# A change to a kernel

A Trainium2 kernel in Tile. Each change is traced through the code before it is run; then its result is given, and at the end why.

## The inputs

From the reference program:

~~~python
D_MODEL = 1024
BATCH = 1
SEQ = 512
DEPTH = 2
DEC_BATCH = 8
DEC_SEQ = 4
PAST_LEN = 2048
PAGE_SIZE = 128
N_MIXERS = 2
N_DELTA_LAYERS = (DEPTH + 1) // 2
N_SWA_LAYERS = DEPTH // 2
DN_QK_HEADS = 8
DN_V_HEADS = 16
DN_V_PER_QK = DN_V_HEADS // DN_QK_HEADS
DN_HEAD_K = 128
DN_HEAD_V = 128
DN_KEY_DIM = DN_QK_HEADS * DN_HEAD_K
DN_VAL_DIM = DN_V_HEADS * DN_HEAD_V
DN_CONV_DIM = 2 * DN_KEY_DIM + DN_VAL_DIM
DN_CONV = 4
DN_CHUNK = 64
DN_IN_DIM = DN_CONV_DIM + DN_VAL_DIM + 2 * DN_V_HEADS
SWA_HEADS = 16
SWA_KV_HEADS = 4
SWA_GROUPS = SWA_HEADS // SWA_KV_HEADS
SWA_HEAD_DIM = 64
SWA_QKV_DIM = (SWA_HEADS + 2 * SWA_KV_HEADS) * SWA_HEAD_DIM
SWA_SCALE = SWA_HEAD_DIM ** -0.5
WINDOW = 128
D_FF = -(-8 * D_MODEL // (3 * 256)) * 256
RMS_EPS = 1e-6
L2_EPS = 1e-6
kernel_name = "hybrid_gdn_swa_sink_alibi_step"
_drawn_inputs = setup_inputs
def setup_inputs(seed: int = 0) -> dict:
    key = jax.random.key(seed)
    ks = jax.random.split(key, 26)
    f32 = jnp.float32
    nrm = lambda k, shape, scale: jax.random.normal(k, shape, f32) * scale
    NA, NB = N_DELTA_LAYERS, N_SWA_LAYERS
    cache_rows = min(WINDOW, PAST_LEN)
    dt = jnp.exp(jax.random.uniform(ks[13], (NA, DN_V_HEADS), f32, math.log(1e-3), math.log(1e-1)))
    return {
        "x_prompt": nrm(ks[0], (BATCH, SEQ, D_MODEL), 1.0),
        "x_sample": nrm(ks[1], (DEC_BATCH, DEC_SEQ, D_MODEL), 1.0),
        "state_conv": nrm(ks[2], (NA, DEC_BATCH, DN_CONV - 1, DN_CONV_DIM), 1.0),
        "state_delta": nrm(ks[3], (NA, DEC_BATCH, DN_V_HEADS, DN_HEAD_K, DN_HEAD_V), 0.5),
        "cache_k": nrm(ks[4], (NB, DEC_BATCH, cache_rows, SWA_KV_HEADS, SWA_HEAD_DIM), 1.0),
        "cache_v": nrm(ks[5], (NB, DEC_BATCH, cache_rows, SWA_KV_HEADS, SWA_HEAD_DIM), 1.0),
        "norm_mix": 1.0 + nrm(ks[6], (DEPTH, D_MODEL), 0.05),
        "norm_ffn": 1.0 + nrm(ks[7], (DEPTH, D_MODEL), 0.05),
        "norm_final": 1.0 + nrm(ks[8], (D_MODEL,), 0.05),
        "dn_w_in": nrm(ks[9], (NA, D_MODEL, DN_IN_DIM), D_MODEL ** -0.5),
        "dn_conv_w": nrm(ks[10], (NA, DN_CONV, DN_CONV_DIM), DN_CONV ** -0.5),
        "dn_a_log": jnp.log(jax.random.uniform(ks[11], (NA, DN_V_HEADS), f32, 1.0, 16.0)),
        "dn_dt_bias": dt + jnp.log(-jnp.expm1(-dt)),
        "dn_norm_w": 1.0 + nrm(ks[12], (NA, DN_HEAD_V), 0.05),
        "dn_w_out": nrm(ks[14], (NA, DN_VAL_DIM, D_MODEL), DN_VAL_DIM ** -0.5),
        "swa_w_qkv": nrm(ks[15], (NB, D_MODEL, SWA_QKV_DIM), D_MODEL ** -0.5),
        "swa_b_qkv": nrm(ks[16], (NB, SWA_QKV_DIM), 0.02),
        "swa_sinks": nrm(ks[17], (NB, SWA_HEADS), 1.0),
        "swa_w_o": nrm(ks[18], (NB, SWA_HEADS * SWA_HEAD_DIM, D_MODEL), (SWA_HEADS * SWA_HEAD_DIM) ** -0.5),
        "swa_b_o": nrm(ks[19], (NB, D_MODEL), 0.02),
        "ffn_w_gu": nrm(ks[20], (DEPTH, D_MODEL, 2 * D_FF), D_MODEL ** -0.5),
        "ffn_w_down": nrm(ks[21], (DEPTH, D_FF, D_MODEL), D_FF ** -0.5),
    }
def setup_inputs(seed=0):
    import zlib
    import numpy as np
    out = dict(_drawn_inputs(seed))
    spreads = {}
    factors = {'swa_b_qkv': 2.82, 'swa_sinks': 3.278, 'swa_b_o': 3.445}
    for name, (base, spread) in spreads.items():
        noise = np.random.default_rng([zlib.crc32(name.encode()), seed]).standard_normal(out[name].shape)
        drawn = base * np.exp(spread * noise) if base else spread * noise
        out[name] = __import__('jax').numpy.asarray(drawn.astype(out[name].dtype))
    for name, factor in factors.items():
        out[name] = (out[name] * factor).astype(out[name].dtype)
    return out
~~~

## The kernel

This version passes the check below. Parts that the changes do not touch are left out, as marked.

~~~python
from contextlib import ExitStack
import numpy as np
import concourse.bass as bass
import concourse.tile as tile
from concourse import mybir
from concourse._compat import with_exitstack
F32 = mybir.dt.float32
F32R = mybir.dt.float32r
BF16 = mybir.dt.bfloat16
AF = mybir.ActivationFunctionType
ALU = mybir.AluOpType
P = 128
SEQ = 512
NB = 8
NT = 4
TOK = SEQ + NB * NT
CUT = 256
HALVES = ((0, CUT), (CUT, TOK))
DM = 1024
KD = DM // P
DFF = 2816
KF = DFF // P
NCH = SEQ // P
CONVW = 3 + SEQ + NB * (3 + NT)
YW = CONVW - 3
YS = 3 + SEQ
EPS = 1e-6
PREB = 2
KQB = 3
ACC, PT = 2, 2
QB = 6
WRAW, WHI = 3, 3
PLAN = ("ba kq0 rn gt t0 p0 v0 s0 m0 kq1 v1 c0 t1 p1 z0 kq2 o0 s1 m1 v2 p2 "
        "c1 t2 z1 o1 kq3 s2 m2 v3 t3 c2 z2 p3 z3 o2 s3 m3 c3 wa wb o3")
PLAN_A = "kv q0 q3 a0 q1 a1 q2 a3 q5 q4 a2 s0 q6 q7 a7 s1 a6 a4 a5 w0 w1"
NEG = -1.0e30
def _layout(fields):
    out, off = {}, 0
    for name, n in fields:
        out[name] = (off, n)
        off += n
    return out, off
PAR, PAR_N = _layout([
# ... lines 44 to 46 left out
KON, KON_N = _layout([
    ("ident", 128), ("delta", 8), ("selba", 32), ("selS", 32), ("selJ", 2), ("partk", 1), ("partu", 1), ("slopes", 4),
])
KG, KG_N = _layout([
    ("maskp", 256), ("masks", 256), ("utri", 128), ("utris", 128), ("onesb", 128), ("sel", 5),
])
KA, KA_N = _layout([("rel", 256), ("rels", 160)])
def hw(f):
    return HALVES[f][1] - HALVES[f][0]
def hc(f):
    return slice(*HALVES[f])
SLOPES = [float(np.float32(2.0 ** (-8.0 * (i + 1) / 16))) for i in range(16)]
# ... lines 59 to 65 left out
):
    nc = tc.nc
    PS = bass.MemoryType.PSUM
    PE, DVE, ACT, POOL = nc.tensor, nc.vector, nc.scalar, nc.gpsimd
    cpool = ctx.enter_context(tc.tile_pool(name="cpool", bufs=1))
    wpool = ctx.enter_context(tc.tile_pool(name="wpool", bufs=2))
    hpool = ctx.enter_context(tc.tile_pool(name="hpool", bufs=1))
    tpool = ctx.enter_context(tc.tile_pool(name="tpool", bufs=2))
    pools = {}
    def psum_pools(stack, **bufs):
        for tag, n in bufs.items():
            pools[tag] = stack.enter_context(tc.tile_pool(name=f"ps_{tag}", bufs=n, space=PS))
    dpool = ctx.enter_context(tc.tile_pool(name="dpool", bufs=2, space=bass.MemoryType.DRAM))
    def bank(tag, name):
        return pools[tag].tile([P, 512], F32, tag=tag, name=name)
    def tmp(tag, name):
        return tpool.tile([P, CONVW + 5], F32, tag=tag, name=name, bufs=3 if tag == "y" else PREB)
    par = cpool.tile([P, PAR_N], F32, name="par")
    kon = cpool.tile([P, KON_N], F32, name="kon")
    ones = cpool.tile([P, P], F32, name="ones")
    DVE.memset(ones, 1.0)
    mhalf = cpool.tile([P, 17], F32, name="mhalf")
    DVE.memset(mhalf, -0.5)
    ACT.activation(cpool.tile([P, 1], F32, name="warm"), ones[:, 0:1], AF.Exp)
    nc.sync.dma_start(par, par_d)
    def pc(name, i=0, n=1):
        o = PAR[name][0]
        return par[:, o + i:o + i + n]
    def kc(name):
        o, w = KON[name]
        return kon[:, o:o + w]
    ident = kc("ident")
    def load_w(src, n, name):
        raw = wpool.tile([P, 512], F32, tag="wraw", name=f"wr_{name}", bufs=WRAW)
        nc.sync.dma_start(raw[:, :n], src)
        return raw
    def split_w(raw, o, n, name):
        hi = wpool.tile([P, 512], F32R, tag="whi", name=f"wh_{name}", bufs=WHI)
        ACT.copy(hi[:, :n], raw[:, o:o + n])
        lo = wpool.tile([P, 512], F32R, tag="wlo", name=f"wl_{name}", bufs=WHI)
        DVE.tensor_tensor(lo[:, :n], raw[:, o:o + n], hi[:, :n], ALU.subtract)
        return hi, lo
    fillers = []
# ... lines 109 to 118 left out
        def run(f, k0, nj, hi, lo, only=None):
            for j in range(nj) if only is None else (only,):
                xh, xl = rhs(k0 + j)
                if fillers and j % 2 == 0:
                    fillers.pop(0)()
                sl = slice(j * m, (j + 1) * m)
                for wi, (wt, xt) in enumerate(((hi, xh), (hi, xl), (lo, xh))):
                    PE.matmul(
                        ps[f][:m, :hw(f)], lhsT=wt[:, sl], rhs=xt[:, hc(f)],
                        start=(k0 + j == 0 and wi == 0), stop=(k0 + j == total - 1 and wi == 2),
                    )
        def split(p):
            if early is not None:
                return early.pop(0)
            k0, nj, raw, o, nm = p
            return (k0, nj, *split_w(raw, o, nj * m, nm))
# ... lines 135 to 146 left out
    def halves(ps, *aps):
        for f in range(2):
            yield (ps[f][:, :hw(f)], *(ap[:, hc(f)] for ap in aps))
    h_hi, h_lo = {}, {}
    st = {}
    def norm_sq(idx, kt, xt):
        if kt == 0:
            st["ss"] = (tmp("y", "ss0")[:, :TOK] if idx == 0 else ss1) if idx < 2 else npool.tile([P, TOK], F32, tag="ss", name=f"ss{idx}")
            ACT.activation(st["ss"], xt, AF.Square)
        else:
            sq = tmp("pre", f"sq{idx}_{kt}")
            ACT.activation(sq[:, :TOK], xt, AF.Square)
            DVE.tensor_tensor(st["ss"], st["ss"], sq[:, :TOK], ALU.add)
    def norm_split(idx, kt, xt):
        hi = hpool.tile([P, TOK], F32R, tag=f"hh{kt}", name=f"hh{idx}_{kt}")
        lo = hpool.tile([P, TOK], F32R, tag=f"hl{kt}", name=f"hl{idx}_{kt}")
        nw = pc("norm", idx * 8 + kt)
        ACT.activation(hi, xt, AF.Identity, scale=nw)
        DVE.scalar_tensor_tensor(lo, xt, nw, hi, ALU.mult, ALU.subtract)
        h_hi[kt], h_lo[kt] = hi, lo
    def norm_feed(idx, kt, xt):
        norm_split(idx, kt, xt)
        norm_sq(idx, kt, xt)
    def rsqrt_col(out, v, n):
        POOL.tensor_tensor(out, v, mhalf[:, :n], ALU.pow)
    def rstd_rows(sums, idx, pool, ctag, rtag, dg, r=None, fs=(0, 1)):
# ... lines 173 to 180 left out
        v = pool.tile([P, n], F32, tag="nv", name=f"nv{idx}_{fs[0]}")
        DVE.tensor_scalar(v, pcol[:, 0:n], 1.0 / DM, EPS, ALU.mult, ALU.add)
        y = pool.tile([P, n], F32, tag="ny", name=f"ny{idx}_{fs[0]}")
# ... lines 184 to 196 left out
    def norm_rstd(idx, ctag="pt", rtag="sc"):
        dg = npool.tile([P, 6, P], F32, tag="ndg", name=f"ndg{idx}")
        r = npool.tile([P, TOK], F32, tag="rstd", name=f"rstd{idx}")
        return rstd_rows([st["ss"]], idx, npool, ctag, rtag, dg, r)
    def hrhs(k):
        return h_hi[k], h_lo[k]
    ogsc = dpool.tile([KD, P, TOK], F32, tag="ogsc", name="ogsc", bufs=1)
    nc.scalar.dma_start(kon, kon_d)
    with ExitStack() as gctx:
        psum_pools(gctx, acc=3, t=2, c=2, v=1)
        with tc.tile_pool(name="x0", bufs=1) as npool:
# ... lines 208 to 210 left out
            for kt in range(KD):
                xt = npool.tile([P, TOK], F32, name=f"x0_{kt}")
# ... lines 213 to 217 left out
        def renorm(tiles, rstd0):
            for kt, hn in enumerate(tiles):
                (nc.sync if kt % 2 else nc.scalar).dma_start(hn, xT[:, kt, :])
                (DVE if kt % 2 else POOL).tensor_tensor(hn, hn, rstd0, ALU.mult)
            for kt, hn in enumerate(tiles):
                hi = hpool.tile([P, TOK], F32R, tag=f"hh{kt}", name=f"hh0n_{kt}")
                lo = hpool.tile([P, TOK], F32R, tag=f"hl{kt}", name=f"hl0n_{kt}")
                ACT.mul(hi, hn, pc("norm", kt))
                DVE.scalar_tensor_tensor(lo, hn, pc("norm", kt), hi, ALU.mult, ALU.subtract)
                h_hi[kt], h_lo[kt] = hi, lo
        xsc = [dpool.tile([KD, P, TOK], F32, tag=f"xsc{i}", name=f"xsc{i}", bufs=1) for i in range(3)]
        def w_out_pass(i, ops):
            k0, n = ((0, 8), (8, 4), (12, 4))[i]
            for m in range(KD):
                xt = tmp("y", f"xr{i}_{m}")[:, :TOK]
                nc.sync.dma_start(xt, xsc[i - 1][m] if i else xT[:, m, :])
                ps = dense(w_out[m][:, k0 * P:(k0 + n) * P], f"wo{i}_{m}", lambda k: ops[k], [n])
                for p, xi in halves(ps, xt):
                    DVE.tensor_tensor(xi, p, xi, ALU.add)
                nc.sync.dma_start(xsc[i][m], xt)
                if i == 2:
                    norm_feed(1, m, xt)
        def w_out_first():
            ops = []
            for kt in range(KD):
                og = tmp("y", f"ogl{kt}")[:, :TOK]
                nc.sync.dma_start(og, ogsc[kt])
                hi = hpool.tile([P, TOK], F32R, tag=f"hh{kt}", name=f"oh{kt}")
                lo = hpool.tile([P, TOK], F32R, tag=f"hl{kt}", name=f"ol{kt}")
                ACT.copy(hi, og)
                DVE.tensor_tensor(lo, og, hi, ALU.subtract)
                ops.append((hi, lo))
            w_out_pass(0, ops)
        ops, ss1 = gdn(gctx, tc, locals())
        w_out_pass(2, ops)
    npool = ctx.enter_context(tc.tile_pool(name="npool", bufs=1))
    xpool = ctx.enter_context(tc.tile_pool(name="xpool", bufs=1))
    x = [xpool.tile([P, TOK], F32, name=f"x{kt}") for kt in range(KD)]
    def ffn(layer, nidx):
        with ExitStack() as fctx:
            psum_pools(fctx, sc=2, pt=1, acc=5)
            apool = fctx.enter_context(tc.tile_pool(name=f"apool{layer}", bufs=1))
# ... lines 260 to 264 left out
            for i in range(KF):
# ... lines 266 to 276 left out
                hi = apool.tile([P, TOK], F32R, name=f"ah{layer}_{i}")
                lo = apool.tile([P, TOK], F32R, name=f"al{layer}_{i}")
# ... lines 279 to 292 left out
    def finish(src, ah, al):
        m = KD - 1
        wh, wl = [], []
        for i, k in enumerate(range(0, KF, 4)):
            n = min(4, KF - k) * P
            raw = load_w(src[:, k * P:k * P + n], n, f"wdl{i}")
            wh.append(hpool.tile([P, TOK], F32R, tag=f"hh{i}", name=f"wdlh{i}"))
            wl.append(hpool.tile([P, TOK], F32R, tag=f"hl{i}", name=f"wdll{i}"))
# ... lines 301 to 303 left out
        for f in range(2):
# ... lines 305 to 310 left out
            with tc.high_priority():
# ... lines 312 to 314 left out
                dg = npool.tile([P, 6, P], F32, tag="ndg", name=f"ndg4_{f}")
# ... lines 316 to 332 left out
def gdn(ctx, tc, env):
    nc, PE, DVE, ACT, POOL = (env[k] for k in ("nc", "PE", "DVE", "ACT", "POOL"))
    tmp, bank, dense, halves = (env[k] for k in ("tmp", "bank", "dense", "halves"))
    pc, kc, ident, ones, hrhs, rsqrt_col = (env[k] for k in ("pc", "kc", "ident", "ones", "hrhs", "rsqrt_col"))
    fillers = env["fillers"]
    dpool, ogsc = env["dpool"], env["ogsc"]
    w_in, w_ba, sconv, sdelta = env["w_in"], env["w_ba"], env["sconv"], env["sdelta"]
    cs_out, sp_out, ss_out, kg_d = env["cs_out"], env["sp_out"], env["ss_out"], env["kg_d"]
    c1 = ctx.enter_context(tc.tile_pool(name="g1", bufs=1))
    maskp = c1.tile([P, 256], BF16, name="maskp")
    masks = c1.tile([P, 256], BF16, name="masks")
    sel = c1.tile([68, 5], F32R, name="sel")
    identr = c1.tile([P, P], BF16, name="identr")
    dnw = c1.tile([P, 1], F32, name="dnw")
    DVE.tensor_scalar(dnw, pc("dnw"), 0.5, None, ALU.mult)
    delta = kc("delta")
    N = 68
    col = {}
    def newcol(name, n=N):
        col[name] = c1.tile([P, n], F32, name=f"c_{name}")
        return col[name]
    p2 = ctx.enter_context(tc.tile_pool(name="g2", bufs=2))
    def big(tag, name, bufs, dt=F32, rows=P):
        return p2.tile([rows, 1024], dt, tag=tag, name=name, bufs=bufs)
    rstd0 = env["rstd_rows"](
        [env["st"]["ss"]], 0, p2, "v", "t", big("sub", "ndg0", 3).rearrange("p (a b) -> p a b", b=P)[:, :6],
        p2.tile([P, TOK], F32, tag="z", name="rstd0", bufs=4))
    def proj_ba():
        ps = dense(w_ba, "wba", hrhs, [8], m=32, kouter=True, early=env["w_ba0"])
        baT = p2.tile([P, TOK], F32, tag="z", name="baT", bufs=4)[:32]
        for p, o in halves(ps, baT):
            ACT.copy(o, p[:32])
        return baT
    def gates(baT):
        kg = p2.tile([P, 16, P], F32, tag="BA", name="kg", bufs=4).rearrange("p a b -> p (a b)")
        nc.scalar.dma_start(kg[:, :KG_N], kg_d)
        def kgc(name):
            o, w = KG[name]
            return kg[:, o:o + w]
        packs = []
        def small(n):
            if not packs or packs[-1][1] + n > 512:
                t = p2.tile([P, 4, P], F32, tag="Vb", name=f"gk{len(packs)}", bufs=6)
                packs.append([t.rearrange("p a b -> p (a b)"), 0])
            t, o = packs[-1]
            packs[-1][1] = o + n
            return t[:, o:o + n]
        ACT.copy(maskp, kgc("maskp"))
# ... lines 381 to 393 left out
        X = small(2 * N)
# ... lines 395 to 411 left out
        s2 = small(2 * N)
# ... lines 413 to 438 left out
        G = newcol("G")
        DVE.tensor_copy(G, gp[:, 0:N])
        GL = small(N)
# ... lines 442 to 449 left out
        DVE.tensor_scalar(newcol("bh"), beta, 0.5, None, ALU.mult)
    def conv_silu(m, slot, cso, scst, emit, r=None):
        ps = dense(w_in[m], f"win{m}", hrhs, [8])
        pre = tmp("pre", f"pre{m}")
# ... lines 454 to 471 left out
        def srows(t):
            return t[:, YS:CONVW].rearrange("p (b t) -> p b t", t=3 + NT)[:, :, :NT]
        return emit(th, y, srows(th), srows(y))
    def sil(out, th, y):
        DVE.scalar_tensor_tensor(out, th, 1.0, y, ALU.add, ALU.mult)
    def hv(t):
        return t.rearrange("p (h c) -> p h c", h=4)
    class Grp:
        pass
    def open_group(g):
        q = Grp()
        q.g = g
        q.cso = p2.tile([P, 8, 27], F32, tag="cso", name=f"cso{g}", bufs=1)
        q.scst = p2.tile([P, 8, 24], F32, tag="scst", name=f"scst{g}", bufs=1)
        nc.sync.dma_start(q.scst, sconv[:, 8 * g:8 * g + 8])
        return q
    def proj_kq(q):
        g = q.g
        kq = p2.tile([P, 2, NCH, 2, P], F32, tag="KQ", name=f"KQ{g}", bufs=KQB)
        q.KQ = [kq[:, 0], kq[:, 1]]
        q.O = kq
        q.KQS = p2.tile([P, 2, P], F32, tag="KQS", name=f"KQS{g}")
        kqsv = q.KQS.rearrange("p c (h b t) -> p c h b t", h=4, t=NT)
        for kind in range(2):
            for j in range(2):
                def emit(th, y, ths, ys, j=j, kind=kind):
                    sil(q.KQ[j][:, :, kind, :], th[:, :SEQ].rearrange("p (n c) -> p n c", n=NCH),
                        y[:, :SEQ].rearrange("p (n c) -> p n c", n=NCH))
                    for i in range(2):
                        sil(kqsv[:, kind, 2 * j + i], ths, ys)
                conv_silu((8 if kind == 0 else 0) + 2 * g + j, 2 * kind + j, q.cso, q.scst, emit,
                          rstd0 if g == 0 else None)
    def tphase(q):
        g, KQ, KQS = q.g, q.KQ, q.KQS
        ssk = p2.tile([P, 9], F32, tag="ssk", name=f"ssk{g}")
        ssq = q.ssq = p2.tile([P, 9], F32, tag="ssq", name=f"ssq{g}", bufs=3)
        q.Kt = big("Kt", f"Kt{g}", 2).rearrange("p (j n c) -> p j n c", j=2, n=NCH)
        for j in range(2):
            for kind in range(2):
# ... lines 511 to 513 left out
                for n in range(NCH):
                    junk = p2.tile([P, P], BF16, tag="junk", bufs=1, name=f"jk{g}_{j}_{kind}_{n}")
# ... lines 516 to 520 left out
        q.KtS = p2.tile([P, P], F32, tag="KtS", name=f"KtS{g}", bufs=1)
        for kind in range(2):
            PE.transpose(pt[:, kind * P:(kind + 1) * P], KQS[:, kind, :], ident)
        for kind in range(2):
            junk = p2.tile([P, P], BF16, tag="junk", bufs=1, name=f"jks{g}_{kind}")
# ... lines 526 to 530 left out
        rk = p2.tile([P, 9], F32, tag="rk", name=f"rk{g}")
        rsqrt_col(rk, ssk, 9)
        lk = p2.tile([P, 9], F32, tag="lk", name=f"lk{g}")
        ACT.activation(lk, ssk, AF.Ln)
        def pcol(name):
            return col[name][:, 0:64].rearrange("p (n h) -> p n h", h=16)[:, :, 4 * g:4 * g + 4]
        def bc(t, j):
            return t[:, 4 * j:4 * j + 4].unsqueeze(2).to_broadcast([P, NCH, 2])
        cbk = q.cbk = p2.tile([P, 17], F32, tag="cbk", name=f"cbk{g}")
        ckd = q.ckd = p2.tile([P, 17], F32, tag="ckd", name=f"ckd{g}")
        R = p2.tile([P, 34], F32, tag="R", name=f"R{g}")
# ... lines 542 to 548 left out
        Rh = p2.tile([P, 34], F32R, tag="Rh", name=f"Rh{g}")
        DVE.tensor_copy(Rh, R)
        RR = p2.tile([P, 68], F32, tag="RR", name=f"RR{g}")
        RRv = RR[:, 0:64].rearrange("p (n l r) -> p n l r", n=NCH, l=2)
        def v8(t):
            return t[:, 0:32].rearrange("p (n r) -> p n r", n=NCH)
# ... lines 555 to 571 left out
        D1 = dpool.tile([4, NCH, 4, 32, 32], F32, tag="D1", name=f"D1_{g}")
        for hf in range(2):
            ba = p2.tile([P, 2, 4, 2, P], F32, tag="BA", name=f"BA{g}_{hf}", bufs=4)
            q.BA.append(ba)
            for n2 in range(2):
# ... lines 577 to 581 left out
                for j in range(2):
# ... lines 583 to 587 left out
                    for i in range(2):
                        h = 2 * j + i
                        e = p2.tile([P, 256], F32, tag="E", name=f"E{g}_{n}_{h}", bufs=2)
# ... lines 591 to 595 left out
            for b in range(4):
                bs = slice(32 * b, 32 * b + 32)
                nc.sync.dma_start(
                    D1[b, 2 * hf:2 * hf + 2].rearrange("n h s c -> s (n h) c"),
                    ba[bs, :, :, 0, bs].rearrange("p n h c -> p (n h) c"),
                )
        pes = bank("t", f"pes{g}")
        PE.matmul(pes[:, 0:256], lhsT=sel[:, 4:5].to_broadcast([68, P]), rhs=bd[:, 0:2].rearrange("p a b -> p (a b)"),
                  start=True, stop=False)
        PE.matmul(pes[:, 0:256], lhsT=identr, rhs=masks, start=False, stop=True)
        PE.matmul(pes[:, 256:512], lhsT=KQS[:, 0, :], rhs=KQS.rearrange("p a b -> p (a b)"), start=True, stop=True)
        es = p2.tile([P, 256], F32, tag="E", name=f"Es{g}", bufs=2)
        ACT.activation(es, pes[:, 0:256], AF.Exp, bias=col["nG"][:, 64 + g:65 + g])
        BAs = q.BAs = p2.tile([P, 2, P], F32, tag="BAs", name=f"BAs{g}")
        DVE.scalar_tensor_tensor(BAs.rearrange("p a b -> p (a b)"), pes[:, 256:512], rk[:, 8:9], es, ALU.mult, ALU.mult)
        Lb = big("sub", f"Lb{g}", 3)
        nc.sync.dma_start(Lb, D1.rearrange("b n h s c -> (b n h) (s c)").unsqueeze(0).to_broadcast([2, 64, 1024]))
        Lb = Lb.rearrange("p (s c) -> p s c", s=32)
        TU = big("sub", f"Tn{g}", 3)
        Tn = TU[:, :512].rearrange("p (s c) -> p s c", s=32)
# ... lines 616 to 618 left out
        for j in range(31):
            r_, w = 31 - j, j // 2 + 1
            tt = p2.tile([P, 136], F32, tag="subt", name=f"subt{g}_{j}", bufs=1)
            tv = tt[:, :r_ * w].rearrange("p (a b) -> p a b", b=w)
            POOL.tensor_tensor(tv, Lb[:, j, j + 1:32].unsqueeze(2).to_broadcast([P, r_, w]),
                              Tn[:, j, 0:w].unsqueeze(1).to_broadcast([P, r_, w]), ALU.mult)
            POOL.tensor_tensor(Tn[:, j + 1:32, 0:w], Tn[:, j + 1:32, 0:w], tv, ALU.subtract)
        Tt = Lb.rearrange("p s c -> p (s c)")[:, :512].rearrange("p (c s) -> p c s", s=32)
        DVE.tensor_copy(Tt, Tn.rearrange("p a b -> p b a"))
        D2 = dpool.tile([2, 4, NCH, 4, 32, 32], F32, tag="D2", name=f"D2_{g}")
# ... lines 629 to 632 left out
        TU = TU.rearrange("p (u c) -> p u c", c=64)
# ... lines 634 to 644 left out
        MT = p2.tile([P, P], F32, tag="s128", name=f"MT{g}", bufs=3)
# ... lines 646 to 648 left out
        Mn = p2.tile([P, P], F32, tag="s128", name=f"Mn{g}", bufs=3)
# ... lines 650 to 652 left out
        M1 = p2.tile([P, P], F32, tag="s128", name=f"M1{g}", bufs=3)
# ... lines 654 to 656 left out
        q.TTs = p2.tile([P, P], F32, tag="TTs", name=f"TTs{g}")
# ... lines 658 to 660 left out
    def merge(q):
        g, TU = q.g, q.TU
        for hf in range(2):
            ba = q.BA[hf]
            us = [(n2, h, 8 * hf + 4 * n2 + h) for n2 in range(2) for h in range(4)]
            def plain(t):
                return t.rearrange("p (b k c) -> p b c k", k=2, c=16)
            W1 = p2.tile([P, 8, 32], F32, tag="E", name=f"W1{g}_{hf}", bufs=2)
# ... lines 669 to 681 left out
            def v8c(t):
                return t.rearrange("p (n h c) -> p n h c", n=2, h=4)
            ACT.copy(ba[0:32, :, :, 0, 32:64], v8c(py[0:32, 0:256]))
            ACT.copy(TU[32:64, 8 * hf:8 * hf + 8, 0:32].rearrange("p u (k c) -> p u c k", k=2),
                     py[32:64, 0:256].rearrange("p (u c k) -> p u c k", u=8, k=2))
            ACT.copy(ba[64:96, :, :, 0, 96:128], v8c(py[64:96, 0:256]))
            pw2 = bank("v", f"pw2{g}_{hf}")
            for i, (n2, h, u_) in enumerate(us):
                c = slice(i * 64, i * 64 + 64)
                PE.matmul(pw2[64:128, c], lhsT=ba[0:64, n2, h, 0, 64:128], rhs=plain(TU[0:64, u_, :]), start=True, stop=True)
            W2 = p2.tile([P, 8, 64], F32, tag="un", name=f"W2{g}_{hf}", bufs=1)
            ACT.mul(W2[64:128].rearrange("p h c -> p (h c)"), pw2[64:128, 0:512], -1.0)
            py2 = bank("v", f"py2{g}_{hf}")
            for i, (n2, h, u_) in enumerate(us):
                c = slice(i * 64, i * 64 + 64)
                PE.matmul(py2[0:64, c], lhsT=W2[64:128, i, :], rhs=ba[64:128, n2, h, 0, 64:128], start=True, stop=True)
            ACT.copy(ba[0:64, :, :, 0, 64:128], v8c(py2[0:64, 0:512]))
    def proj_v(q):
        g = q.g
        q.Vb = [p2.tile([P, 4, P], F32, tag="Vb", name=f"Vb{g}_{n}", bufs=6) for n in range(NCH)]
        q.VS = p2.tile([P, 4, NB, NT], F32, tag="VS", name=f"VS{g}")
        for h in range(4):
            def emit(th, y, ths, ys):
                sil(q.VS[:, h], ths, ys)
                sil(y[:, :SEQ], th[:, :SEQ], y[:, :SEQ])
                return y
            VT = conv_silu(16 + 4 * g + h, 4 + h, q.cso, q.scst, emit)
            pv = bank("v", f"pv{g}_{h}")
            for n in range(NCH):
                PE.transpose(pv[:, n * P:(n + 1) * P], VT[:, n * P:(n + 1) * P], ident)
            for n in range(NCH):
                cc = n * 16 + 4 * g + h
                ACT.mul(q.Vb[n][:, h, :], pv[:, n * P:(n + 1) * P], col["bh"][:, cc:cc + 1])
        nc.gpsimd.dma_start(cs_out[:, 8 * g:8 * g + 8], q.cso)
    def chain(q):
        g, KQ = q.g, q.KQ
        S = p2.tile([P, 4, P], F32, tag="S", name=f"S{g}", bufs=1)
        def outputs(n, un):
            Of = q.O[:, :, n].rearrange("p j i c -> p j (i c)")
            po = bank("c", f"po{g}_{n}")
            for h in range(4):
                PE.matmul(po[:, h * P:(h + 1) * P], lhsT=q.BA[n // 2][:, n % 2, h, 1, :], rhs=un[:, h], start=True, stop=True)
            pov = po.rearrange("p (j c) -> p j c", j=2)
            if n > 0:
                DVE.tensor_tensor(Of, pov, Of, ALU.add)
            else:
                ACT.copy(Of, pov)
        for n in range(NCH):
            V = q.Vb[n]
            Kd = p2.tile([P, 4, P], F32, tag="Kd", name=f"Kd{g}_{n}", bufs=1)
# ... lines 732 to 751 left out
            un = p2.tile([P, 4, P], F32, tag="un", name=f"un{g}_{n}", bufs=1)
            ACT.copy(un.rearrange("p a b -> p (a b)"), pu)
            pS = bank("c", f"pS{g}_{n}")
            for h in range(4):
                PE.matmul(pS[:, h * P:(h + 1) * P], lhsT=Kd[:, h, :], rhs=un[:, h], start=True, stop=True)
            if n > 0:
                for h in range(4):
                    cc = n * 16 + 4 * g + h
                    DVE.scalar_tensor_tensor(S[:, h], S[:, h], col["eGl"][:, cc:cc + 1], pS[:, h * P:(h + 1) * P],
                                             ALU.mult, ALU.add)
            else:
                DVE.tensor_copy(S.rearrange("p a b -> p (a b)"), pS)
            outputs(n, un)
        nc.gpsimd.dma_start(sp_out[4 * g:4 * g + 4].rearrange("h k v -> k h v"), S)
    def states(q):
        g, KQS = q.g, q.KQS
        Sg = q.Sg = [p2.tile([P, 16, P], F32, tag="Sg", name=f"Sg{g}_{i}", bufs=2) for i in range(2)]
        for i in range(2):
            nc.sync.dma_start(Sg[i], sdelta[g, :, 16 * i:16 * i + 16])
        kqp = p2.tile([P, 3, 2, P], BF16, tag="kqp", name=f"kqp{g}", bufs=1)
        rem = p2.tile([P, 2, P], F32, tag="E", name=f"kqr{g}", bufs=2)
        ACT.copy(kqp[:, 0], KQS)
        DVE.tensor_tensor(rem, KQS, kqp[:, 0], ALU.subtract)
        ACT.copy(kqp[:, 1], rem)
        DVE.tensor_tensor(kqp[:, 2], rem, kqp[:, 1], ALU.subtract)
        kqi = kqp.rearrange("p r c (i t) -> p r c i t", t=NT)
        q.pks = [bank("c", f"pks{g}_{f}") for f in range(2)]
        def product(i):
            f, j = i // 16, i % 16
            out = q.pks[f][:, 24 * j:24 * j + 24].rearrange("p (r c t) -> p r c t", r=3, t=NT)
            def go():
                if j % 8 == 0:
                    S = Sg[f][:, j:j + 8]
                    r1 = p2.tile([P, 8, P], F32, tag="sub", name=f"r1{g}_{i}", bufs=3)
                    r2 = p2.tile([P, 8, P], BF16, tag="r2", name=f"r2{g}_{i}", bufs=1)
                    top = [t.rearrange("p i c -> p (i c)").bitcast(BF16).rearrange("p (i c k) -> p i c k", i=8, k=2)[:, :, :, 1]
                           for t in (S, r1)]
                    DVE.tensor_tensor(r1, S, top[0], ALU.subtract)
                    DVE.tensor_tensor(r2, r1, top[1], ALU.subtract)
                    q.parts = (top[0], top[1], r2)
                for n, t in enumerate(q.parts):
                    PE.matmul(out[:, 0:3 - n], lhsT=t[:, j % 8], rhs=kqi[:, 0:3 - n, :, i, :],
                              start=j + n == 0, stop=j == 15 and n == 2)
            return go
        fillers.extend(product(i) for i in range(32))
    def parts(name, rows, part, work, out, g):
        dr = dpool.tile([32, 4, P], F32, tag=name, name=f"{name}d{g}")
        nc.sync.dma_start(dr.rearrange("m h c -> h m c"), rows)
        rep, hi = work[:, :512], work[:, 512:]
        for d in range(4):
            nc.sync.dma_start(rep[32 * d:32 * d + 32], dr[8 * d:8 * d + 8].rearrange("m h c -> m (h c)")
                              .unsqueeze(0).to_broadcast([4, 8, 512]))
        ACT.copy(hi.bitcast(F32R), rep)
        DVE.scalar_tensor_tensor(out, hi, kc(part), rep, ALU.mult, ALU.subtract)
        return out
    def sample(q):
        while fillers:
            fillers.pop(0)()
        g, Sg = q.g, q.Sg
        ksT = p2.tile([P, 256], F32, tag="E", name=f"ksT{g}", bufs=2)
        for f in range(2):
            kv = ksT.rearrange("p (c f i t) -> p f c i t", c=2, f=2, t=NT)[:, f]
            pv = q.pks[f][:, :384].rearrange("p (i r c t) -> p r c i t", r=3, c=2, t=NT)
            ACT.copy(kv, pv[:, 0])
            for r in range(1, 3):
                DVE.tensor_tensor(kv, pv[:, r], kv, ALU.add)
        pk2 = bank("c", f"pk2{g}")
        PE.transpose(pk2[:, 0:P], q.VS.rearrange("p h b t -> p (h b t)"), ident)
        for kind in range(2):
            PE.transpose(pk2[:, (1 + kind) * P:(2 + kind) * P], ksT[:, kind * P:(kind + 1) * P], ident)
        rs = p2.tile([P, P], F32, tag="s128", name=f"rs{g}", bufs=3)
        ACT.mul(rs, pk2[:, 0:P], col["bh"][:, 64 + g:65 + g])
        DVE.scalar_tensor_tensor(rs, pk2[:, P:2 * P], q.cbk[:, 16:17], rs, ALU.mult, ALU.add)
        Os = q.Os = p2.tile([P, P], F32, tag="Os", name=f"Os{g}", bufs=1)
        ACT.mul(Os, pk2[:, 2 * P:3 * P], col["eG"][:, 64 + g:65 + g])
        pus = bank("c", f"pus{g}")
        PE.matmul(pus[:, 0:P], lhsT=q.TTs, rhs=rs, start=True, stop=True)
        us = p2.tile([P, P], F32, tag="s128", name=f"us{g}", bufs=3)
        ACT.copy(us, pus[:, 0:P])
        pos = bank("c", f"pos{g}")
        PE.matmul(pos[:, 0:P], lhsT=q.BAs[:, 1, :], rhs=us, start=True, stop=True)
        DVE.tensor_tensor(Os, pos[:, 0:P], Os, ALU.add)
        us2 = p2.tile([P, P], F32, tag="s128", name=f"us2{g}", bufs=3)
        ACT.mul(us2, us, q.ckd[:, 16:17])
        work = big("sub", f"wk{g}", 3)
        kp = parts("ks", q.KtS, "partk", work, p2.tile([P, 512], F32R, tag="Kd", name=f"kp{g}", bufs=1), g)
        up = parts("us", us2, "partu", work, p2.tile([P, 512], F32R, tag="un", name=f"up{g}", bufs=1), g)
        Ue = big("sub", f"Ue{g}", 3, F32R).rearrange("p (h j c) -> p h j c", h=4, j=2)
        for j in range(2):
            ACT.mul(Ue[:, :, j], up.rearrange("p (h c) -> p h c", h=4), kc("selJ")[:, j:j + 1])
        for f in range(2):
            for d in range(4):
                rows = slice(32 * d, 32 * d + 32)
                pS = bank("c", f"pSs{g}_{f}_{d}")
                for h in (2 * f, 2 * f + 1):
                    PE.matmul(pS[:, (h % 2) * 256:(h % 2 + 1) * 256], lhsT=kp[rows, h * P:(h + 1) * P],
                              rhs=Ue[rows, h].rearrange("p j c -> p (j c)"), start=True, stop=True)
                for b in range(4):
                    i = (b // 2) * 8 + 2 * d + b % 2
                    s_ = Sg[f][:, i]
                    DVE.scalar_tensor_tensor(s_, s_, col["eGlS"][:, g * 32 + 16 * f + i:g * 32 + 16 * f + i + 1],
                                             pS[:, b * P:(b + 1) * P], ALU.mult, ALU.add)
        for i in range(2):
            nc.gpsimd.dma_start(ss_out[g, :, 16 * i:16 * i + 16], Sg[i])
    spare = []
    def proj_z(q):
        g = q.g
        q.z = []
        if g == 2:
            spare.append(p2.tile([P, 2 * P * 8], F32, tag="KQ", name="zk", bufs=KQB))
        for h in range(4):
            ps = dense(w_in[32 + 4 * g + h], f"wz{g}_{h}", hrhs, [8])
            th = tmp("pre", f"zt{g}_{h}")[:, :TOK]
            if g == 3 and h < 3:
                z = spare[0][:, h * TOK:(h + 1) * TOK]
            else:
                z = p2.tile([P, TOK], F32, tag="z", name=f"z{g}_{h}", bufs=4)
            for p, t, o in halves(ps, th, z):
                ACT.activation(t, p, AF.Tanh, scale=0.5)
                DVE.scalar_tensor_tensor(o, t, 1.0, p, ALU.add, ALU.mult)
            q.z.append(z)
    def out(q):
        g = q.g
        if g < 3:
            sso = p2.tile([P, 17], F32, tag="sso", name=f"sso{g}")
            for n in range(NCH):
                for h in range(4):
                    junk = p2.tile([P, P], BF16, tag="junk", bufs=1, name=f"jo{g}_{n}_{h}")
                    ACT.activation(junk, q.O[:, h // 2, n, h % 2], AF.Square, accum_out=sso[:, n * 4 + h:n * 4 + h + 1])
            junk = p2.tile([P, P], BF16, tag="junk", bufs=1, name=f"jos{g}")
# ... lines 882 to 887 left out
            ro = p2.tile([P, 17], F32, tag="ro", name=f"ro{g}")
# ... lines 889 to 892 left out
            oTs = p2.tile([P, P], F32, tag="s128", name=f"oTs{g}", bufs=3)
            ACT.copy(oTs, pTs[:, 0:P])
            for h in range(4):
                pT = bank("c", f"pT{g}_{h}")
                for n in range(NCH):
                    O = q.O[:, h // 2, n, h % 2]
# ... lines 899 to 903 left out
        else:
            sso = p2.tile([P, 17], F32, tag="sso", name=f"sso{g}")
            ro = p2.tile([P, 17], F32, tag="ro", name=f"ro{g}")
            junk = p2.tile([P, P], BF16, tag="junk", bufs=1, name=f"jos{g}")
# ... lines 908 to 913 left out
            oTs = p2.tile([P, P], F32, tag="s128", name=f"oTs{g}", bufs=3)
# ... lines 915 to 917 left out
            for n in range(NCH):
                c4, cols = slice(4 * n, 4 * n + 4), slice(n * P, (n + 1) * P)
                for h in range(4):
                    junk = p2.tile([P, P], BF16, tag="junk", bufs=1, name=f"jo{g}_{n}_{h}")
# ... lines 922 to 927 left out
                for h in range(4):
                    O = q.O[:, h // 2, n, h % 2]
# ... lines 930 to 939 left out
        for tag, n in (("KQ", KQB), ("BA", 4), ("BA", 4)):
            t = p2.tile([P, 2 * P * 8], F32R, tag=tag, name=f"og{g}_{len(places)}", bufs=n)
# ... lines 942 to 951 left out
    def renormed():
        tiles = []
        for i in range(2):
            t = p2.tile([P, 16, P], F32, tag="BA", name=f"xn{i}", bufs=4).rearrange("p a b -> p (a b)")
            tiles += [t[:, k * TOK:(k + 1) * TOK] for k in range(3)]
        env["renorm"](tiles + [p2.tile([P, TOK], F32, tag="z", name=f"xnz{i}", bufs=4) for i in range(2)], rstd0)
# ... lines 958 to 975 left out
    return groups[3].ops, p2.tile([P, TOK], F32, tag="z", name="ss1", bufs=4)
def attention(tc, env):
    nc, PE, DVE, ACT, POOL = (env[k] for k in ("nc", "PE", "DVE", "ACT", "POOL"))
    tmp, bank, dense, halves = (env[k] for k in ("tmp", "bank", "dense", "halves"))
# ... lines 980 to 983 left out
    with ExitStack() as ctx:
        env["psum_pools"](ctx, acc=ACC, sc=2, pt=PT, po=1, sp=1)
        c1 = ctx.enter_context(tc.tile_pool(name="a1", bufs=1))
        p2 = ctx.enter_context(tc.tile_pool(name="a2", bufs=2))
        rstd = env["norm_rstd"](2, "po", "pt")
        ka = c1.tile([P, KA_N], F32, name="ka")
        nc.sync.dma_start(ka, ka_d)
        biass = c1.tile([P, 4, 160], F32, name="biass")
        for kv in range(4):
            DVE.tensor_scalar(biass[:, kv], ka[:, 256:416], kc("slopes")[:, kv:kv + 1], None, ALU.mult)
        kT = c1.tile([P, 2, TOK], F32, name="kT")
        kh = c1.tile([P, 2, 2, SEQ], F32R, name="kh")
        kl = c1.tile([P, 2, 2, SEQ], F32R, name="kl")
        for c in range(2):
            POOL.memset(kl[64 * c:64 * c + 64, 1 - c].bitcast(F32).rearrange("p a s -> p (a s)"), 0.0)
        bqs = c1.tile([P, 8], F32, name="bqs")
        DVE.tensor_scalar(bqs, pc("bqkv", 0, 8), 0.125, None, ALU.mult)
        vt = c1.tile([P, 5, 256], F32, name="vt")
        qd = c1.tile([P, 2, 2, NB, 4, NT], F32, name="qd")
        POOL.memset(qd.rearrange("p a c b g t -> p (a c b g t)"), 0.0)
        ops = {}
        def operand(qi):
            if qi not in ops:
                if qi < 4:
                    ops[qi] = [c1.tile([P, TOK], F32R, name=f"ao{r}{qi}") for r in "hl"]
                else:
                    ops[qi] = [hpool.tile([P, TOK], F32R, tag=f"h{r}{qi}", name=f"ao{r}{qi}") for r in "hl"]
            return ops[qi]
        def proj(m, out, scale=None, tag="acc"):
            ps = dense(w_qkv[m], f"wqkv{m}", hrhs, [8], tag=tag)
            t = tmp("pre", f"qkv{m}")[:, :TOK]
            for p, o, r in halves(ps, t, rstd):
                DVE.tensor_tensor(o, p, r, ALU.mult)
            if scale is None:
                DVE.tensor_scalar(out, t, pc("bqkv", m), None, ALU.add)
            else:
                ACT.activation(out, t, AF.Identity, bias=bqs[:, m:m + 1], scale=scale)
        q_ = {}
        def upper(t, name):
            hi = p2.tile([P, SEQ], F32R, tag="hi", name=f"hi{name}", bufs=1)
            ACT.copy(hi, t)
            return hi
        def spread(out, t, d):
            (nc.sync if d else nc.scalar).dma_start(out.bitcast(F32), t.bitcast(F32))
# ... lines 1028 to 1049 left out
        def proj_q(qi):
            a, g = qi // 4, qi % 4
            q = p2.tile([P, TOK], F32, tag="q", name=f"q{qi}")
            proj(qi, q, 0.125)
            qp = q_[qi] = p2.tile([P, 2, SEQ], F32R, tag="qp", name=f"qp{qi}", bufs=QB)
# ... lines 1055 to 1062 left out
        def prompt(qi):
            a, g = qi // 4, qi % 4
            q = q_[qi]
            bias = p2.tile([P, 2, 256], F32, tag="bias", name=f"bias{qi}")
            for c in range(2):
                DVE.tensor_scalar(bias[:, c], ka[:, 0:256], SLOPES[(2 * a + c) * 4 + g], None, ALU.mult)
            s = p2.tile([P, 2, NCH, 256], F32, tag="s", name=f"s{qi}")
            mx = p2.tile([P, 2, NCH], F32, tag="mx", name=f"mx{qi}")
            es = p2.tile([P, 2, NCH], F32, tag="es", name=f"es{qi}")
            sm = p2.tile([P, 2, NCH], F32, tag="sm", name=f"sm{qi}")
# ... lines 1073 to 1099 left out
            for n in range(NCH):
                ptp = bank("pt", f"ptp{qi}_{n}")
                pT = p2.tile([P, 2, 256], F32, tag="pT", name=f"pT{qi}_{n}")
# ... lines 1103 to 1117 left out
        def sample(a):
            ckT = p2.tile([P, NB, P], F32, tag="ckT", name=f"ckT{a}", bufs=1)
            nc.sync.dma_start(ckT, ckT_d[:, a])
            cv = p2.tile([P, NB, P], F32, tag="cv", name=f"cv{a}", bufs=1)
# ... lines 1122 to 1128 left out
            sT = p2.tile([P, 2 * P], F32, tag="sT", name=f"sT{a}", bufs=1)
# ... lines 1130 to 1135 left out
            ss = p2.tile([P, 2, 160], F32, tag="ssm", name=f"ssm{a}", bufs=1)
            m1 = p2.tile([P, 2], F32, tag="m1", name=f"m1{a}")
            m2 = p2.tile([P, 2], F32, tag="m2", name=f"m2{a}")
# ... lines 1139 to 1145 left out
            e1 = p2.tile([P, 2], F32, tag="e1", name=f"e1{a}")
# ... lines 1147 to 1149 left out
            l1 = p2.tile([P, 2], F32, tag="l1", name=f"l1{a}")
# ... lines 1151 to 1160 left out
            pTs = p2.tile([P, 2 * P], F32, tag="pTs", name=f"pTs{a}", bufs=1)
            pTn = p2.tile([32, 2 * P], F32, tag="pTn", name=f"pTn{a}", bufs=1)
# ... lines 1163 to 1173 left out
            os_ = p2.tile([P, NB, 4, NT], F32, tag="os", name=f"os{a}")
# ... lines 1175 to 1224 left out
    same = (s // NT) == (t // NT)
# ... lines 1226 to 1242 left out
    rn = tq[:, None] - (kk % NT)[None]
    rn = np.where((bq[:, None] == (kk // NT)[None]) & (rn >= 0), -rn, NEG)
    c["rels"] = np.concatenate([rc, rn], 1)
    def pack(fields, n):
        out = np.zeros((P, n), np.float32)
        for name, (o, w) in fields.items():
            out[:, o:o + w] = c[name]
        return out
    return pack(KON, KON_N), pack(KG, KG_N), pack(KA, KA_N)
def _pack(a):
    A = {k: np.asarray(v) for k, v in a.items()}
# ... lines 1254 to 1258 left out
    def put(name, v):
        o, w = PAR[name]
        par[:, o:o + w] = v
# ... lines 1262 to 1274 left out
    def cols68(v):
        pr = np.broadcast_to(np.tile(v, NCH), (P, 64))
        sm = np.repeat(v.reshape(4, 4).T, 32, axis=0)
        return np.concatenate([pr, sm], 1)
# ... lines 1279 to 1287 left out
    def wt(w):
        k, n = w.shape
        return w.reshape(k // P, P, n // P, P).transpose(2, 1, 0, 3).reshape(n // P, P, k)
# ... lines 1291 to 1299 left out
def _slots():
    return [m for g in range(4) for m in
            [8 + 2 * g, 9 + 2 * g, 2 * g, 2 * g + 1] + [16 + 4 * g + h for h in range(4)]]
def _head_perm():
    p = []
    for a in range(2):
        for g in range(4):
            for c in range(2):
                h = (2 * a + c) * 4 + g
                p.append(np.arange(h * 64, h * 64 + 64))
    return np.concatenate(p)
_ORDER = ["xT", "par", "kon", "kg", "ka", "sconv", "sdelta", "ckT", "cv",
          "w_in", "w_ba", "w_out", "w_qkv", "w_o", "w_gu", "w_dn"]
_OUT = [("yT", (P, KD, TOK)), ("cs", (P, 32, 27)), ("sp", (16, P, P)), ("ss", (4, P, 32, P)),
# ... lines 1314 to 1322 left out
    def kv(t):
        t = t.reshape(2, 64, 2, P + 32).transpose(3, 2, 0, 1).reshape(P + 32, 4, 64)
        return t[:P].reshape(1, 1, P, 4, 64), t[P:].reshape(1, NB, NT, 4, 64)
    kp, ks = kv(o["kT"])
# ... lines 1327 to 1329 left out
def kernel(**inputs):
# ... lines 1331 to 1335 left out
    for name in _ORDER:
        a = packed[name]
        arrays[f"in_{name}"] = a
        args.append(nc.dram_tensor(f"in_{name}", a.shape, mybir.dt.from_np(a.dtype), kind="ExternalInput").ap())
    for name, shape in _OUT:
        args.append(nc.dram_tensor(f"out_{name}", shape, F32, kind="ExternalOutput").ap())
# ... lines 1342 to 1347 left out
~~~

## The check

Each version is built for the chip and then run in the instruction-level simulator with its race detector on. The run must end, and the outputs must be finite and agree with the reference within bounds. A version can fail by a data race, a semaphore race, a deadlock, NaN or inf, wrong values, a read of memory that it has not written, or a refusal by the build. The simulator fills memory that was never written with NaN and refuses most reads of bytes that still belong to an earlier tile. Tile gives a tile its slot at its first write; tiles of one tag take their slots in the order in which the code first writes them, while other ready work may be reordered; a deadlock over slots is found when the kernel is built.

## Change 1, to the kernel above

~~~diff
--- before.py
+++ after.py
@@ -26,12 +26,13 @@
 YS = 3 + SEQ
 EPS = 1e-6
 PREB = 2
+SGB = 2
 KQB = 3
 ACC, PT = 2, 2
 QB = 6
 WRAW, WHI = 3, 3
-PLAN = ("ba kq0 rn gt t0 p0 v0 s0 m0 kq1 v1 c0 t1 p1 z0 kq2 o0 s1 m1 v2 p2 "
-        "c1 t2 z1 o1 kq3 s2 m2 v3 t3 c2 z2 p3 z3 o2 s3 m3 c3 wa wb o3")
+PLAN = ("ba kq0 rn gt t0 p0 kq1 v0 s0 m0 t1 p1 c0 z0 v1 kq2 o0 s1 m1 t2 "
+        "p2 c1 z1 v2 kq3 o1 s2 m2 t3 c2 z2 v3 p3 z3 o2 s3 m3 c3 wa wb o3")
 PLAN_A = "kv q0 q3 a0 q1 a1 q2 a3 q5 q4 a2 s0 q6 q7 a7 s1 a6 a4 a5 w0 w1"
 NEG = -1.0e30
 def _layout(fields):
@@ -372,7 +373,7 @@
         packs = []
         def small(n):
             if not packs or packs[-1][1] + n > 512:
-                t = p2.tile([P, 4, P], F32, tag="Vb", name=f"gk{len(packs)}", bufs=6)
+                t = p2.tile([P, 4, P], F32, tag="Vb", name=f"gk{len(packs)}", bufs=8)
                 packs.append([t.rearrange("p a b -> p (a b)"), 0])
             t, o = packs[-1]
             packs[-1][1] = o + n
@@ -481,8 +482,8 @@
     def open_group(g):
         q = Grp()
         q.g = g
-        q.cso = p2.tile([P, 8, 27], F32, tag="cso", name=f"cso{g}", bufs=1)
-        q.scst = p2.tile([P, 8, 24], F32, tag="scst", name=f"scst{g}", bufs=1)
+        q.cso = p2.tile([P, 8, 27], F32, tag="cso", name=f"cso{g}", bufs=2)
+        q.scst = p2.tile([P, 8, 24], F32, tag="scst", name=f"scst{g}", bufs=2)
         nc.sync.dma_start(q.scst, sconv[:, 8 * g:8 * g + 8])
         return q
     def proj_kq(q):
@@ -609,7 +610,8 @@
         BAs = q.BAs = p2.tile([P, 2, P], F32, tag="BAs", name=f"BAs{g}")
         DVE.scalar_tensor_tensor(BAs.rearrange("p a b -> p (a b)"), pes[:, 256:512], rk[:, 8:9], es, ALU.mult, ALU.mult)
         Lb = big("sub", f"Lb{g}", 3)
-        nc.sync.dma_start(Lb, D1.rearrange("b n h s c -> (b n h) (s c)").unsqueeze(0).to_broadcast([2, 64, 1024]))
+        for k in range(2):
+            nc.sync.dma_start(Lb[64 * k:64 * k + 64], D1.rearrange("b n h s c -> (b n h) (s c)"))
         Lb = Lb.rearrange("p (s c) -> p s c", s=32)
         TU = big("sub", f"Tn{g}", 3)
         Tn = TU[:, :512].rearrange("p (s c) -> p s c", s=32)
@@ -698,7 +700,7 @@
             ACT.copy(ba[0:64, :, :, 0, 64:128], v8c(py2[0:64, 0:512]))
     def proj_v(q):
         g = q.g
-        q.Vb = [p2.tile([P, 4, P], F32, tag="Vb", name=f"Vb{g}_{n}", bufs=6) for n in range(NCH)]
+        q.Vb = [p2.tile([P, 4, P], F32, tag="Vb", name=f"Vb{g}_{n}", bufs=8) for n in range(NCH)]
         q.VS = p2.tile([P, 4, NB, NT], F32, tag="VS", name=f"VS{g}")
         for h in range(4):
             def emit(th, y, ths, ys):
@@ -763,11 +765,13 @@
                 DVE.tensor_copy(S.rearrange("p a b -> p (a b)"), pS)
             outputs(n, un)
         nc.gpsimd.dma_start(sp_out[4 * g:4 * g + 4].rearrange("h k v -> k h v"), S)
+    def load_states(q, h, why):
+        S = p2.tile([P, 8, P], F32, tag="Sg", name=f"Sg{why}{q.g}_{h}", bufs=SGB)
+        nc.sync.dma_start(S, sdelta[q.g, :, 8 * h:8 * h + 8])
+        return S
     def states(q):
         g, KQS = q.g, q.KQS
-        Sg = q.Sg = [p2.tile([P, 16, P], F32, tag="Sg", name=f"Sg{g}_{i}", bufs=2) for i in range(2)]
-        for i in range(2):
-            nc.sync.dma_start(Sg[i], sdelta[g, :, 16 * i:16 * i + 16])
+        Sg = {}
         kqp = p2.tile([P, 3, 2, P], BF16, tag="kqp", name=f"kqp{g}", bufs=1)
         rem = p2.tile([P, 2, P], F32, tag="E", name=f"kqr{g}", bufs=2)
         ACT.copy(kqp[:, 0], KQS)
@@ -778,10 +782,12 @@
         q.pks = [bank("c", f"pks{g}_{f}") for f in range(2)]
         def product(i):
             f, j = i // 16, i % 16
+            if j % 8 == 0:
+                Sg[i // 8] = load_states(q, i // 8, "p")
             out = q.pks[f][:, 24 * j:24 * j + 24].rearrange("p (r c t) -> p r c t", r=3, t=NT)
             def go():
                 if j % 8 == 0:
-                    S = Sg[f][:, j:j + 8]
+                    S = Sg[i // 8]
                     r1 = p2.tile([P, 8, P], F32, tag="sub", name=f"r1{g}_{i}", bufs=3)
                     r2 = p2.tile([P, 8, P], BF16, tag="r2", name=f"r2{g}_{i}", bufs=1)
                     top = [t.rearrange("p i c -> p (i c)").bitcast(BF16).rearrange("p (i c k) -> p i c k", i=8, k=2)[:, :, :, 1]
@@ -807,7 +813,7 @@
     def sample(q):
         while fillers:
             fillers.pop(0)()
-        g, Sg = q.g, q.Sg
+        g = q.g
         ksT = p2.tile([P, 256], F32, tag="E", name=f"ksT{g}", bufs=2)
         for f in range(2):
             kv = ksT.rearrange("p (c f i t) -> p f c i t", c=2, f=2, t=NT)[:, f]
@@ -839,20 +845,19 @@
         Ue = big("sub", f"Ue{g}", 3, F32R).rearrange("p (h j c) -> p h j c", h=4, j=2)
         for j in range(2):
             ACT.mul(Ue[:, :, j], up.rearrange("p (h c) -> p h c", h=4), kc("selJ")[:, j:j + 1])
-        for f in range(2):
-            for d in range(4):
-                rows = slice(32 * d, 32 * d + 32)
-                pS = bank("c", f"pSs{g}_{f}_{d}")
-                for h in (2 * f, 2 * f + 1):
-                    PE.matmul(pS[:, (h % 2) * 256:(h % 2 + 1) * 256], lhsT=kp[rows, h * P:(h + 1) * P],
+        for h in range(4):
+            S = load_states(q, h, "s")
+            for d0 in (0, 2):
+                pS = bank("c", f"pSs{g}_{h}_{d0}")
+                for d in (d0, d0 + 1):
+                    rows = slice(32 * d, 32 * d + 32)
+                    PE.matmul(pS[:, (d - d0) * 256:(d - d0 + 1) * 256], lhsT=kp[rows, h * P:(h + 1) * P],
                               rhs=Ue[rows, h].rearrange("p j c -> p (j c)"), start=True, stop=True)
                 for b in range(4):
-                    i = (b // 2) * 8 + 2 * d + b % 2
-                    s_ = Sg[f][:, i]
-                    DVE.scalar_tensor_tensor(s_, s_, col["eGlS"][:, g * 32 + 16 * f + i:g * 32 + 16 * f + i + 1],
+                    i = 2 * d0 + b
+                    DVE.scalar_tensor_tensor(S[:, i], S[:, i], col["eGlS"][:, g * 32 + 8 * h + i:g * 32 + 8 * h + i + 1],
                                              pS[:, b * P:(b + 1) * P], ALU.mult, ALU.add)
-        for i in range(2):
-            nc.gpsimd.dma_start(ss_out[g, :, 16 * i:16 * i + 16], Sg[i])
+            nc.gpsimd.dma_start(ss_out[g, :, 8 * h:8 * h + 8], S)
     spare = []
     def proj_z(q):
         g = q.g
~~~

### Trace

1. The hunks in order.
- `SGB = 2` is new and sets the slot count of tag "Sg".
- `PLAN` is reordered: `kq1` now comes before `v0`, `t1 p1` before `c0`, and later groups shift alike.
- `small`: tag "Vb" goes from `bufs=6` to 8.
- `open_group`: "cso" and "scst" go from 1 slot to 2.
- `Lb` is loaded by two DMAs of 64 partitions from `D1`, in place of one broadcast.
- `proj_v`: "Vb" `bufs=8`.
- `load_states` is new: a [128, 8, 128] fp32 tile of tag "Sg", filled from `sdelta[g, :, 8h:8h+8]` on the sync queue.
- `states` and `product`: four "p" loads replace two 16-wide tiles, and `go` reads `Sg[i // 8]`.
- `sample`: `q.Sg` is dropped. The state update loops over `h` and `d0`, reloads the states, fills banks `pSs{g}_{h}_{d0}` of pool "c", and stores per head.

2. The deciding parts of `dense`, `chain`, `tphase`, `conv_silu`, `out` and the plan dispatcher are left out. What follows rests on the printed lines.

3. Space. Per partition, "Sg" was 2 × 16·128·4 = 16384 B and is now 2 × 4096 = 8192 B, a saving of 8192. "Vb" grows by 2 × 2048 = 4096. "cso" grows by 8·27·4 = 864 and "scst" by 8·24·4 = 768. The net is −2464 B before padding, so SBUF shrinks. No PSUM pool changes.

4. The `Lb` load. `D1` as "(b n h) (s c)" is [4·4·4, 32·32] = [64, 1024]. k=0 writes partitions 0–63 and k=1 writes 64–127. These are the same bytes the broadcast [2, 64, 1024] gave, and every partition is written before the POOL loop reads it.

5. The "Sg" slots in `states`. `fillers.extend(product(i) for i in range(32))` runs every `product(i)` at once, so loads p0, p1, p2 and p3 are traced in `states`, ahead of any `go`. p0 and p1 take the two slots. p2 needs the release of p0, whose readers are the two subtracts and the matmuls of `go` 0–7 (`top[0]` is a view of `S`). p3 needs `go` 8–15.
Can that close a cycle? `go` 0 needs `kqp`, the tags "sub" and "r2", and `pks`; none of these is an "Sg" tile. The `go` calls are popped inside a later `dense` or at `while fillers` in `sample`. Later sync DMAs belong to other tags, and ready work may be reordered past the waiting load. The "s" loads follow the flush and each is released by its own `ss_out` store. No cycle shows in these lines.

6. The plan. The letters fit s = `states`, m = `merge`, c = `chain`, and p as the part of `tphase` that writes `q.BA`. Where `sample` is called is left out.
- "cso": `cso0` lives until the `cs_out` store at the end of `v0`. `kq1` now precedes `v0`, hence two slots. `kq2` follows `v1`, and `kq3` follows `v2`, so at most two are live.
- "BA" with 4 slots: `p1` before `c0` holds `BA0_0`, `BA0_1`, `BA1_0` and `BA1_1`, which is four. `p2` follows `c0`, and `p3` follows `c2`.
- "Kt" with 2 slots: `t1` before `c0` holds two, and `t2` comes after `c0`.
- "KQ" with 3 slots: `kq3` now precedes `o1` but follows `o0`, so KQ1, KQ2 and KQ3 are live. `zk` is first written in `z3`, after `o1`.
- "KtS" has `bufs=1`: `t1` writes `KtS1`, and `KtS0` is read in `sample` of group 0. Whether that read is traced before `t1` depends on the dispatcher. A slot deadlock at build stays possible here and cannot be settled.

7. Indices of the new state update. The old form, f=0, d=1: matmul h=0 wrote columns 0–255 from `rows` 32–63, and h=1 wrote 256–511. b=0..3 gave i = 2, 3, 10, 11, so the state index is 8h + 2d + j.
The new form:
- h=0, d0=0: d=0 writes columns 0–255 and d=1 writes 256–511. b=0..3 gives i=0..3, with block b = (d−d0)·2 + j, so i = 2d + j.
- h=1, d0=2: i=4..7, with `eGlS` column g·32+12..15.
- h=3, d0=2: columns up to g·32+31, and the store `ss_out[g, :, 24:32]`.

`sdelta` is an input and the "p" tiles are only read, so the reload holds the original state. The arithmetic matches.

8. The neighbours of the new matmuls on TensorE. For one bank `pS`, the inner loop issues two matmuls back to back:
- d=d0: `lhsT=kp[rows, ...]` and `rhs=Ue[rows, h]` start at partition 32·d0, and the output is `pS[:, 0:256]`.
- d=d0+1: the operands start at partition 32·d0+32, and the output is `pS[:, 256:512]`.

The first trip uses partitions 0–31 and then 32–63. The last trip uses 64–95 and then 96–127. The Trainium skill, TensorE: Matmul & The Clock Gate, states that the row tile follows the start partition of the operands, and that K=32 matmuls in distinct row groups run concurrently, starting a few nanoseconds apart. So these two are different row tiles. Both have M=128 and write all four quadrants of the same 2 KiB bank.

9. Does anything keep them apart? In the old code `rows` was fixed outside `pS = bank(...)`, so both matmuls of a bank shared one row tile and each `d` had its own tile. The change swapped the loops, and `rows` now varies inside one bank.
The two outputs are disjoint columns with no data dependence. Tile gives two TensorE instructions queue order only, which does not cover different row tiles. Start order is not exclusion: the second matmul can begin while the first still streams 256 columns. The Trainium skill, PSUM — Partial Sum Buffer, states that different row tiles may not access one bank at the same time and that software must synchronise them. It reports the collision error as measured for four or more fp32 columns per matmul. No printed line adds a wait between d0 and d0+1.

10. The remaining point is `start=True` on both matmuls. The second clears the bank's written-bits but not the data, and each group is a single matmul, so columns 0–255 keep their values. The DVE reads follow both writes under Tile's bank tracking.

11. Weighing. A slot deadlock from the new plan ("KtS", or the early "Sg" loads) would come first, at build, but it is only possible and rests on unseen lines; the printed counts fit. The bank conflict of steps 8–9 stands in the printed code and is met at `pSs0_0_0` in the first `sample`. The forecast is a failure by a PSUM bank conflict between two unordered TensorE writes.

Verdict before the run: it fails with a data race (chance of passing: 17 in 100).

### Result

The version failed with a data race.

~~~text
PsumBankConflict: PSUM bank conflict (core 0): PE WRITE(pSs0_0_0_1905) and the earlier PE WRITE(pSs0_0_0_1905) both use PSUM bank 6, partitions 0-31, and nothing orders them: the earlier instruction is PE instruction #1154 and engine PE is only synchronized with PE instructions through #1131. PSUM collision: two Tensor Engine matmuls from different row tiles (stationary operands at SBUF partitions 0 and 32, tiling mode 32x128) write the same PSUM bank quadrant (partitions 0-127 and 0-127) without ordering. The PE array runs different row tiles of one tiling mode concurrently; on trn2 this is NRT error 1004 (PSUM_COLLISION) at 4 or more fp32 columns per matmul and silently wrong sums at 1-2 columns.
Prior Instruction I-1906 :  PE Matmult wait:S[Activation_49]>=237 out=[dt.float32@pSs0_0_0_1905_set:[[512, 128], [1, 256]]] in=[dt.float32r@Ue0_1900_set:[[1024, 32], [1, 256]], dt.float32r@kp0_1882_set:[[512, 32], [1, 128]]] start_tensor_calc=True stop_tensor_calc=True tile_size=(32, 128) tile_position=(0, 0) 
Current Instruction I-1907 :  PE Matmult out=[dt.float32@pSs0_0_0_1905_set+256:[[512, 128], [1, 256]]] in=[dt.float32r@Ue0_1900_set+32768:[[1024, 32], [1, 256]], dt.float32r@kp0_1882_set+16384:[[512, 32], [1, 128]]] start_tensor_calc=True stop_tensor_calc=True tile_size=(32, 128) tile_position=(32, 0)  update:S[PE_49]+=24
~~~

## Trying a fix

Steps 8 and 9 found this fault: I-1906 and I-1907, at tile positions (0, 0) and (32, 0), both write `pSs0_0_0_1905` in bank 6. The repair must give every `d` its own bank, as before, while keeping the per-head reload of `S`.

~~~diff
--- before.py
+++ after.py
@@ -848,12 +848,11 @@
         for h in range(4):
             S = load_states(q, h, "s")
-            for d0 in (0, 2):
-                pS = bank("c", f"pSs{g}_{h}_{d0}")
-                for d in (d0, d0 + 1):
-                    rows = slice(32 * d, 32 * d + 32)
-                    PE.matmul(pS[:, (d - d0) * 256:(d - d0 + 1) * 256], lhsT=kp[rows, h * P:(h + 1) * P],
-                              rhs=Ue[rows, h].rearrange("p j c -> p (j c)"), start=True, stop=True)
-                for b in range(4):
-                    i = 2 * d0 + b
+            for d in range(4):
+                rows = slice(32 * d, 32 * d + 32)
+                pS = bank("c", f"pSs{g}_{h}_{d}")
+                PE.matmul(pS[:, 0:256], lhsT=kp[rows, h * P:(h + 1) * P],
+                          rhs=Ue[rows, h].rearrange("p j c -> p (j c)"), start=True, stop=True)
+                for b in range(2):
+                    i = 2 * d + b
                     DVE.scalar_tensor_tensor(S[:, i], S[:, i], col["eGlS"][:, g * 32 + 8 * h + i:g * 32 + 8 * h + i + 1],
                                              pS[:, b * P:(b + 1) * P], ALU.mult, ALU.add)
~~~

Each bank now takes one matmul from one row tile. Two live tiles of pool "c" never share a bank, and a slot is refilled only after its DVE reads, which follow its matmul. Index `i = 2 * d + b` still covers 0 to 7. Sixteen tiles pass through two slots, with no new space. A fault after the first `sample`, in the reordered plan or the state reloads, may still be hidden; a pass is likelier. Chance of passing: 80 in 100.

The patched version passed the check.

The pass confirms that one row tile per bank removes the conflict and that the sums, with `i = 2 * d + b`, meet the reference bounds; the patched version was not run on a chip. The patch cures the fault. It gives up the second matmul in each bank, so each `pS` uses 256 of 512 columns and `sample` takes 16 bank tiles, not 8. The per-head reload stays. A bank for every `d` is one repair and not the only one, as the text before the run has it: a wait between the two matmuls would order them as well.

## Why change 1 failed

The rule comes from the Trainium skill, PSUM — Partial Sum Buffer: different row tiles may not write one bank at once, and software must order them. The earlier kernel set `rows` before taking the bank, so both matmuls of a bank shared a row tile and queue order was enough. A run on a chip would meet the fault too: at 256 columns per matmul, the message gives error 1004 (not run on a chip).

The trace in hindsight. The forecast was right. Steps 8–9 decided it, and step 11 named `pSs0_0_0`. Step 6 likely misread letters of the plan.

Step 6 rested on the left-out dispatcher, and its reading "s = `states`" was a guess; `s` is likely `sample`, which would then precede `t1` and close the "KtS" doubt. Its reading of `p` as the part of `tphase` that writes `q.BA` does not fit the passing kernel's plan, where `p2` precedes `t2`; `p` is likely `states`, so the "BA" count likely belongs at `t`, where it also comes to four.

Step 5 leaned on `dense`, of which only a part is printed. It also counted one reader of p0 too many: only the first subtract reads `S`, while the second reads `r1` and `top[1]`, a view of `r1`. The failing version built and the patched version ran to its end, so neither slot deadlock exists. The race stopped the first check before values were compared; the patched version keeps the state index 2d + j of step 7, and its outputs agreed with the reference within bounds.

To carry over. When the loops around matmuls that use only some of the array's row groups change, check for each PSUM tile that all matmuls of one tiling mode writing the same bank quadrant take their operands from the same start partition. Different row tiles of one tiling mode that write the same bank quadrant need separate banks, or a wait or an explicit drain between them, even when their columns are disjoint.
